# A change to a kernel

A Trainium2 kernel in Tile. Each change is traced through the code before it is run; then its result is given, and at the end why.

## The inputs

From the reference program:

~~~python
D_MODEL = 1024
BATCH = 1
SEQ = 512
DEPTH = 2
N_A = DEPTH // 2
N_B = DEPTH - N_A
MEM_LEN = 256
MEM_HEADS = 4
MEM_HEAD_DIM = D_MODEL // 8
MEM_WIDTH = MEM_HEADS * MEM_HEAD_DIM
CONV_DIM = D_MODEL
CONV_WIDTH = 3
FOX_HEADS = 8
FOX_HEAD_DIM = D_MODEL // FOX_HEADS
FOX_WIDTH = FOX_HEADS * FOX_HEAD_DIM
D_FF = ((8 * D_MODEL // 3 + 255) // 256) * 256
Q_BLOCK = 128
RMS_EPS = 1e-6
NEG_INF = float(np.finfo(np.float32).min)
kernel_name = 'yoco_shortconv_fox_macaron_memory'
_drawn_inputs = setup_inputs
def setup_inputs(seed: int = 0) -> dict:
    key = jax.random.key(seed)
    ks = jax.random.split(key, 20)
    f32 = jnp.float32
    def w(k, shape, fan_in):
        return jax.random.normal(k, shape, f32) * (fan_in ** -0.5)
    def gain(k, shape):
        return 1.0 + 0.02 * jax.random.normal(k, shape, f32)
    a_in_cols = 3 * CONV_DIM + MEM_WIDTH
    b_in_cols = FOX_WIDTH + MEM_WIDTH
    return {
        'x': jax.random.normal(ks[0], (BATCH, SEQ, D_MODEL), f32),
        'mem': jax.random.normal(ks[1], (BATCH, MEM_LEN, D_MODEL), f32),
        'ffn_norm': gain(ks[2], (DEPTH, 2, D_MODEL)),
        'ffn_w_gate_up': w(ks[3], (DEPTH, 2, D_MODEL, 2 * D_FF), D_MODEL),
        'ffn_w_down': w(ks[4], (DEPTH, 2, D_FF, D_MODEL), D_FF),
        'mix_norm': gain(ks[5], (DEPTH, D_MODEL)),
        'mem_norm': gain(ks[6], (D_MODEL,)),
        'mem_w_kv': w(ks[7], (DEPTH, D_MODEL, 2 * MEM_WIDTH), D_MODEL),
        'a_w_in': w(ks[8], (N_A, D_MODEL, a_in_cols), D_MODEL),
        'a_conv_w': w(ks[9], (N_A, CONV_WIDTH, CONV_DIM), CONV_WIDTH),
        'a_w_out': w(ks[10], (N_A, CONV_DIM + MEM_WIDTH, D_MODEL), CONV_DIM + MEM_WIDTH),
        'kv_norm': gain(ks[11], (D_MODEL,)),
        'w_kvf': w(ks[12], (D_MODEL, 2 * FOX_WIDTH + FOX_HEADS), D_MODEL),
        'b_f': jax.random.uniform(ks[13], (FOX_HEADS,), f32, minval=1.0, maxval=6.0),
        'b_w_q': w(ks[14], (N_B, D_MODEL, b_in_cols), D_MODEL),
        'b_w_out': w(ks[15], (N_B, FOX_WIDTH + MEM_WIDTH, D_MODEL), FOX_WIDTH + MEM_WIDTH),
        'final_norm': gain(ks[16], (D_MODEL,)),
    }
def setup_inputs(seed=0):
    import zlib
    import numpy as np
    out = dict(_drawn_inputs(seed))
    spreads = {}
    factors = {'ffn_norm': 3.481, 'mem_norm': 8.0, 'kv_norm': 8.0, 'final_norm': 2.856}
    for name, (base, spread) in spreads.items():
        noise = np.random.default_rng([zlib.crc32(name.encode()), seed]).standard_normal(out[name].shape)
        drawn = base * np.exp(spread * noise) if base else spread * noise
        out[name] = __import__('jax').numpy.asarray(drawn.astype(out[name].dtype))
    for name, factor in factors.items():
        out[name] = (out[name] * factor).astype(out[name].dtype)
    return out
~~~

## The kernel

This version passes the check below. Lines that stand in the diff are not repeated here, as marked.

~~~python
from contextlib import ExitStack
import numpy as np
import concourse.bass as bass
import concourse.tile as tile
from concourse import mybir
from concourse._compat import with_exitstack
F32 = mybir.dt.float32
F32R = mybir.dt.float32r
AF = mybir.ActivationFunctionType
ALU = mybir.AluOpType
AX = mybir.AxisListType
PSUM = bass.MemoryType.PSUM
P = 128
T = 512
D = 1024
KD = D // P
FF = 2816
NF = FF // P
HALVES = [(0, 11), (11, 22)]
ML = 256
MH = 4
NH = 8
# ... lines 23 to 67 stand in the diff
@with_exitstack
def model(ctx: ExitStack, tc: tile.TileContext, A, out):
    nc = tc.nc
    cpool = ctx.enter_context(tc.tile_pool(name="cpool", bufs=1))
    wpool = ctx.enter_context(tc.tile_pool(name="wpool", bufs=2))
    spool = ctx.enter_context(tc.tile_pool(name="spool", bufs=1))
    small = ctx.enter_context(tc.tile_pool(name="small", bufs=4))
    ppool = ctx.enter_context(tc.tile_pool(name="ppool", bufs=1, space=PSUM))
    W = Weights(nc, wpool)
    count = [0]
    def name(s):
        count[0] += 1
        return f"{s}_{count[0]}"
    SLOTS = {"s": 62, "t": 12}
    def slot(tag="s", dt=F32):
        return spool.tile([P, T], dt, tag=tag, name=name(tag), bufs=SLOTS[tag])
# ... lines 84 to 90 stand in the diff
    epst = cpool.tile([P, 1], F32, name="epst")
    ident = cst[:, C_ID : C_ID + P]
    ones = cst[:, C_ONE : C_ONE + P]
    ut = cst[:, C_UT : C_UT + T]
    def mm3(ps, wh, wl, xh, xl, first, last):
        nc.tensor.matmul(ps, wh, xh, start=first, stop=False)
        nc.tensor.matmul(ps, wh, xl, start=False, stop=False)
        nc.tensor.matmul(ps, wl, xh, start=False, stop=last)
    def split(src, hi, lo):
        nc.scalar.activation(hi, src, AF.Copy)
        nc.vector.tensor_tensor(out=lo, in0=src, in1=hi.bitcast(F32), op=ALU.subtract)
    def split_scaled(src, g, hi, lo):
        nc.scalar.activation(hi, src, AF.Copy, scale=g)
        nc.vector.scalar_tensor_tensor(
            out=lo, in0=src, scalar=g, in1=hi.bitcast(F32), op0=ALU.mult, op1=ALU.subtract
# ... lines 106 to 151 stand in the diff
        def add(self, k, x):
            self.hi[k], self.lo[k] = parts()
            g = vec[:, self.col + k : self.col + k + 1]
            split_scaled(x, g, self.hi[k], self.lo[k])
    def chunks(ap):
        for i in range(ap.shape[0]):
            W.add(ap[i])
    def plan_ffn(n):
        for a, b in HALVES:
# ... lines 161 to 193 stand in the diff
        ps = [bank() for _ in range(nb)]
        for half in range(4):
            wh, wl = W.next()
            for b in range(nb):
                c = slice(b * P, (b + 1) * P)
                for i in range(2):
# ... lines 200 to 357 stand in the diff
        w = [vec[:, V_CONV + 3 * ch + i : V_CONV + 3 * ch + i + 1] for i in range(3)]
        nc.scalar.activation(acc, v, AF.Copy, scale=w[2])
        for back, wi in ((1, w[1]), (2, w[0])):
            nc.vector.scalar_tensor_tensor(
                out=acc[:, back:], in0=v[:, : T - back], scalar=wi, in1=acc[:, back:],
                op0=ALU.mult, op1=ALU.add,
            )
        nc.vector.tensor_tensor(out=gc, in0=pb, in1=rb, op=ALU.mult)
# ... lines 366 to 389 stand in the diff
    wf = W.next()
    psf = bank("aux")
    for b in range(TB):
        c = slice(b * P, (b + 1) * P)
        o = psf[:, b * NH : (b + 1) * NH]
        for k in range(KD):
            m = slice(k * NH, (k + 1) * NH)
            mm3(o, kvn.hi[k][:, c], kvn.lo[k][:, c], wf[0][:, m], wf[1][:, m], k == 0, k == KD - 1)
        nc.vector.scalar_tensor_tensor(
            out=z[:, b, :], in0=o, scalar=rkvc[:, b : b + 1], in1=vec[:, V_BF : V_BF + NH],
            op0=ALU.mult, op1=ALU.add,
        )
    nc.vector.scalar_tensor_tensor(out=e, in0=z, scalar=-1.0, in1=z, op0=ALU.mult, op1=ALU.min)
    nc.scalar.activation(e, e, AF.Exp)
    nc.vector.tensor_scalar(out=w1, in0=e, scalar1=1.0, scalar2=None, op0=ALU.add)
    nc.scalar.activation(lw, w1, AF.Ln)
    nc.vector.reciprocal(rw, w1)
    nc.vector.scalar_tensor_tensor(out=dw, in0=w1, scalar=-1.0, in1=e, op0=ALU.add, op1=ALU.subtract)
# ... lines 408 to 478 stand in the diff
        k, n = w.shape[-2] // P, w.shape[-1] // P
        v = w.reshape(*w.shape[:-2], k, P, n, P)
        return np.moveaxis(v, (-2, -3), (-4, -3))
    def pairs(t, per):
        n = t.shape[0]
        v = t.reshape(n // per, per, *t.shape[1:])
        return np.ascontiguousarray(np.moveaxis(v, 1, 2)).reshape(n // per, P, -1)
    def moving(w):
        n = w.shape[1] // T
        v = w.reshape(2, 4, P, n, T).transpose(3, 0, 2, 1, 4)
        return np.ascontiguousarray(v).reshape(2 * n, P, 4 * T)
    def cols(v):
        return np.asarray(v).reshape(-1, P).T
    g = {}
    g["xT"] = np.ascontiguousarray(a["x"][0].T.reshape(KD, P, T).transpose(1, 0, 2))
    g["memT"] = np.ascontiguousarray(a["mem"][0].T.reshape(KD, P, ML).transpose(1, 0, 2))
    gu = tiles(a["ffn_w_gate_up"].reshape(4, D, 2 * FF))
    gu = np.stack([gu[:, :NF], gu[:, NF:]], axis=3)
    g["gu"] = np.ascontiguousarray(gu).reshape(4, NF, P, 2048)
    g["dn"] = np.ascontiguousarray(tiles(a["ffn_w_down"].reshape(4, FF, D))).reshape(4, KD, P, FF)
    mkv = a["mem_w_kv"]
    g["mkv"] = np.stack(
        [np.concatenate([pairs(tiles(mkv[l][:, :T]), 2), moving(mkv[l][:, T:])]) for l in range(2)]
    )
    t = tiles(a["a_w_in"][0])
    order = [24, 25, 26, 27] + [i for c in range(KD) for i in (8 + c, 16 + c, c)]
    g["ain"] = pairs(t[order], 2)
    def outw(w):
        t = tiles(w)
        return np.concatenate([pairs(t[:, :, KD:], 4), pairs(t[:, :, :KD], 2)])
    g["wout"] = np.stack([outw(a["a_w_out"][0]), outw(a["b_w_out"][0])])
    kvf = a["w_kvf"]
    g["wv"] = moving(kvf[:, D : 2 * D])
    g["wf"] = np.ascontiguousarray(kvf[:, 2 * D :].reshape(KD, P, NH).transpose(1, 0, 2)).reshape(P, -1)
    tk, tq = tiles(kvf[:, :D]), tiles(a["b_w_q"][0])
    g["wqm"] = pairs(tq[NH:], 2)
    g["wk"], g["wq"] = pairs(tk, 2), pairs(tq[:NH], 2)
    vec = np.zeros((P, NVEC), f)
    vec[:, V_FFN : V_FFN + 32] = cols(a["ffn_norm"])
    vec[:, V_MIX : V_MIX + 16] = cols(a["mix_norm"])
    vec[:, V_MEM : V_MEM + 8] = cols(a["mem_norm"])
    vec[:, V_KV : V_KV + 8] = cols(a["kv_norm"])
    vec[:, V_FIN : V_FIN + 8] = cols(a["final_norm"])
    vec[:, V_CONV : V_CONV + 24] = a["a_conv_w"][0].reshape(3, KD, P).transpose(2, 1, 0).reshape(P, 24)
    vec[:, V_BF : V_BF + NH] = np.broadcast_to(a["b_f"], (P, NH))
    g["vec"] = vec
    cst = np.zeros((P, NCONST), f)
    cst[:, C_ID : C_ID + P] = np.eye(P)
# ... lines 527 to 536 stand in the diff
    from concourse.bass_utils import run_bass_kernel_spmd
    given = laid_out({k: np.asarray(v) for k, v in inputs.items()})
    nc = bacc.Bacc("TRN2", target_bir_lowering=False, num_devices=1)
    arrays, aps = {}, {}
    for k, v in given.items():
        v = np.ascontiguousarray(v)
        arrays[f"in_{k}"] = v
        aps[k] = nc.dram_tensor(
            f"in_{k}", v.shape, mybir.dt.from_np(v.dtype), kind="ExternalInput"
        ).ap()
    out = nc.dram_tensor("out_0", (P, KD, T), F32, kind="ExternalOutput").ap()
    with tile.TileContext(nc) as tc:
        model(tc, aps, out)
    r = run_bass_kernel_spmd(nc, [arrays], core_ids=[0])
    got = r.results[0]["out_0"]
    return np.ascontiguousarray(got.transpose(1, 0, 2).reshape(D, T).T)[None]
~~~

## The check

Each version is built for the chip and then run in the instruction-level simulator with its race detector on. The run must end, and the outputs must be finite and agree with the reference within bounds. A version can fail by a data race, a semaphore race, a deadlock, NaN or inf, wrong values, a read of memory that it has not written, or a refusal by the build. The simulator fills memory that was never written with NaN and refuses most reads of bytes that still belong to an earlier tile. Tile gives a tile its slot at its first write; tiles of one tag take their slots in the order in which the code first writes them, while other ready work may be reordered; a deadlock over slots is found when the kernel is built.

## Change 1, to the kernel above

~~~diff
--- before.py
+++ after.py
@@ -23,45 +23,52 @@
 TB = T // P
 EPS = 1e-6
 SCALE = P**-0.5
-NEG = float(np.finfo(np.float32).min)
+NEG = -(2.0**126)
 V_FFN, V_MIX, V_MEM, V_KV, V_FIN, V_CONV, V_BF, NVEC = 0, 32, 48, 56, 64, 72, 96, 104
-C_ID, C_ONE, C_UT, NCONST = 0, 128, 256, 768
+C_ID, C_ONE, C_UT, C_MASK, NCONST = 0, 128, 256, 768, 896
 class Weights:
     LOAD, SPLIT = 1, 2
     def __init__(self, nc, pool):
         self.nc, self.pool = nc, pool
         self.todo, self.pieces, self.raw, self.parts = [], [], {}, {}
         self.loaded = self.split = self.used = 0
-    def add(self, ap, widths=(1024, 1024)):
+    def add(self, ap, widths=(1024, 1024), step=2048):
         at = 0
         for w in widths:
-            self.pieces.append((len(self.todo), at, w))
+            self.pieces.append((len(self.todo), at, w, step))
             at += w
         assert at == ap.shape[1]
-        self.todo.append(ap)
-    def _load(self, n):
-        ap = self.todo[n]
+        self.todo.append((ap, step))
+    def load(self):
+        n = self.loaded
+        ap, step = self.todo[n]
         w = ap.shape[1]
         raw = self.pool.tile([P, 2048], F32, tag="wr", name=f"wr{n}", bufs=2)
-        self.nc.sync.dma_start(out=raw[:, :w], in_=ap)
+        for a in range(0, w, step):
+            c = slice(a, min(a + step, w))
+            self.nc.sync.dma_start(out=raw[:, c], in_=ap[:, c])
+            yield
         self.raw[n] = raw
+        self.loaded += 1
     def _split(self, i):
-        n, at, w = self.pieces[i]
+        n, at, w, step = self.pieces[i]
         while self.loaded < min(len(self.todo), n + 1 + self.LOAD):
-            self._load(self.loaded)
-            self.loaded += 1
-        raw = self.raw[n][:, at : at + w]
+            for _ in self.load():
+                pass
+        raw = self.raw[n]
         hi = self.pool.tile([P, 1024], F32R, tag="wh", name=f"wh{i}", bufs=3)
         lo = self.pool.tile([P, 1024], F32R, tag="wl", name=f"wl{i}", bufs=3)
-        self.nc.scalar.activation(hi[:, :w], raw, AF.Copy)
-        self.nc.vector.tensor_tensor(
-            out=lo[:, :w], in0=raw, in1=hi[:, :w].bitcast(F32), op=ALU.subtract
-        )
+        for a in range(0, w, step):
+            c, r = slice(a, min(a + step, w)), slice(at + a, at + min(a + step, w))
+            self.nc.scalar.activation(hi[:, c], raw[:, r], AF.Copy)
+            self.nc.vector.tensor_tensor(
+                out=lo[:, c], in0=raw[:, r], in1=hi[:, c].bitcast(F32), op=ALU.subtract
+            )
         self.parts[i] = (hi, lo)
-    def next(self):
+    def next(self, ahead=SPLIT):
         i = self.used
         self.used += 1
-        while self.split < min(len(self.pieces), i + 1 + self.SPLIT):
+        while self.split < min(len(self.pieces), i + 1 + ahead):
             self._split(self.split)
             self.split += 1
         return self.parts.pop(i)
@@ -84,7 +91,7 @@
     def parts(tag="s"):
         return slot(tag, F32R), slot(tag, F32R)
     def bank(tag="mm", n=T):
-        bufs = {"mm": 6, "aux": 2}[tag]
+        bufs = {"mm": 7, "aux": 1}[tag]
         return ppool.tile([P, n], F32, tag=tag, name=name(tag), bufs=bufs)
     cst = cpool.tile([P, NCONST], F32, name="cst")
     vec = cpool.tile([P, NVEC], F32, name="vec")
@@ -106,46 +113,44 @@
         )
     class Stats:
         def __init__(self, n=T):
-            self.n, self.ss = n, None
-        def add(self, x):
-            n = self.n
+            self.n, self.ss, self.row, self.col = n, None, None, None
+        def add(self, x, c=slice(0, T)):
             sq = slot("t")
-            nc.scalar.activation(sq[:, :n], x, AF.Square)
+            nc.scalar.activation(sq[:, c], x, AF.Square)
             if self.ss is None:
                 self.ss = sq
             else:
                 ss = slot("t")
-                nc.vector.tensor_tensor(
-                    out=ss[:, :n], in0=self.ss[:, :n], in1=sq[:, :n], op=ALU.add
-                )
+                nc.vector.tensor_tensor(out=ss[:, c], in0=self.ss[:, c], in1=sq[:, c], op=ALU.add)
                 self.ss = ss
-        def finish(self):
+        def step1(self, at=0):
             n, nb = self.n, self.n // P
             tot = bank("aux")
             for b in range(nb):
                 nc.tensor.matmul(
                     tot[:, b : b + 1],
-                    self.ss[:, b * P : (b + 1) * P],
+                    self.ss[:, at + b * P : at + (b + 1) * P],
                     ones[:, 0:1],
                     start=True,
                     stop=True,
                 )
             col = small.tile([P, TB], F32, tag="rcol", name=name("rcol"))
             nc.scalar.activation(col[:, :nb], tot[:, :nb], AF.Sqrt, bias=epst, scale=1.0 / D)
-            rc = small.tile([P, TB], F32, tag="rc", name=name("rc"))
-            nc.vector.reciprocal(rc[:, :nb], col[:, :nb])
-            diag = slot("t")
+            self.col = small.tile([P, TB], F32, tag="rc", name=name("rc"))
+            nc.vector.reciprocal(self.col[:, :nb], col[:, :nb])
+            self.diag = slot("t")
             nc.vector.tensor_tensor(
-                out=diag[:, :n].rearrange("p (b c) -> p b c", c=P),
+                out=self.diag[:, :n].rearrange("p (b c) -> p b c", c=P),
                 in0=ident.unsqueeze(1).to_broadcast([P, nb, P]),
-                in1=rc[:, :nb].unsqueeze(2).to_broadcast([P, nb, P]),
+                in1=self.col[:, :nb].unsqueeze(2).to_broadcast([P, nb, P]),
                 op=ALU.mult,
             )
+        def step2(self):
+            n = self.n
             rb = bank("aux")
-            nc.tensor.matmul(rb[:, :n], ones, diag[:, :n], start=True, stop=True)
-            r = small.tile([P, T], F32, tag="r", name=name("r"), bufs=2)
-            nc.scalar.activation(r[:, :n], rb[:, :n], AF.Copy)
-            return r, rc
+            nc.tensor.matmul(rb[:, :n], ones, self.diag[:, :n], start=True, stop=True)
+            self.row = small.tile([P, T], F32, tag="r", name=name("r"), bufs=2)
+            nc.scalar.activation(self.row[:, :n], rb[:, :n], AF.Copy)
     class Normed:
         def __init__(self, col):
             self.col, self.hi, self.lo = col, [None] * KD, [None] * KD
@@ -161,33 +166,44 @@
             chunks(A["gu"][n, a:b])
             for d in range(KD):
                 W.add(A["dn"][n, d][:, a * P : b * P], (6 * P, 5 * P))
+    W.add(A["mkv"][0, 0], step=512)
+    chunks(A["mkv"][0, 1:])
+    chunks(A["mkv"][1])
     plan_ffn(0)
-    chunks(A["mkv"][0])
-    chunks(A["mkv"][1])
     chunks(A["ain"])
     chunks(A["wout"][0])
     plan_ffn(1)
     plan_ffn(2)
     chunks(A["wqm"])
+    chunks(A["wq"][:2])
     chunks(A["wout"][1, :2])
+    chunks(A["wq"][2:])
+    W.add(A["wf"], (KD * NH,))
     chunks(A["wv"])
-    W.add(A["wf"], (KD * NH,))
     chunks(A["wk"])
-    chunks(A["wq"])
     chunks(A["wout"][1, 2:])
     plan_ffn(3)
     X = [slot() for _ in range(KD)]
+    M = [slot() for _ in range(KD // 2)]
+    first = W.load()
     nc.sync.dma_start(out=vec, in_=A["vec"])
-    for k in range(KD):
-        nc.sync.dma_start(out=X[k], in_=A["xT"][:, k, :])
+    next(first)
+    for i, t in enumerate(M):
+        k = slice(2 * i, 2 * i + 2)
+        nc.sync.dma_start(out=t.rearrange("p (a m) -> p a m", m=ML), in_=A["memT"][:, k, :])
+        next(first, None)
+    for _ in first:
+        pass
     nc.sync.dma_start(out=cst, in_=A["cst"])
     nc.vector.memset(epst, EPS)
     def block(w, i):
         return w[0][:, i * P : (i + 1) * P], w[1][:, i * P : (i + 1) * P]
-    def project(nd, n=T):
+    def project(nd, n=T, mid=None):
         w = W.next()
         ps = bank()
         for k in range(KD):
+            if mid and k == 2:
+                mid()
             mm3(ps[:, :n], *block(w, k), nd.hi[k], nd.lo[k], k == 0, k == KD - 1)
         return ps
     def project_tokens(nd, nb):
@@ -200,158 +216,208 @@
                     k, m = 2 * half + i, slice(i * T, (i + 1) * T)
                     mm3(ps[b], nd.hi[k][:, c], nd.lo[k][:, c], wh[:, m], wl[:, m], k == 0, k == KD - 1)
         return ps
-    def ffn(n, x, nd, r, cols, fresh=False):
-        st, nxt = Stats(), [Normed(c) for c in cols]
+    def ffn(n, x, nd, st, cols, fresh=False, tail=None):
+        nst, nxt = Stats(T if tail is None else T // 2), [Normed(c) for c in cols]
         new = list(x)
         for h, (a, b) in enumerate(HALVES):
             m = b - a
             hid = []
             for j in range(m):
-                pg, pu = project(nd), project(nd)
+                begin = st.row is None
+                pg, pu = project(nd), project(nd, mid=st.step1 if begin else None)
+                if begin:
+                    st.step2()
                 t = slot("t")
-                nc.vector.tensor_tensor(out=t, in0=pg, in1=r()[0], op=ALU.mult)
+                nc.vector.tensor_tensor(out=t, in0=pg, in1=st.row, op=ALU.mult)
                 nc.scalar.activation(t, t, AF.Silu)
                 nc.vector.tensor_tensor(out=t, in0=pu, in1=t, op=ALU.mult)
                 hid.append(parts())
                 split(t, *hid[-1])
+            end = h == len(HALVES) - 1
             for d in range(KD):
                 ps = bank()
-                w = None
-                for f in range(m):
-                    if f in (0, 6):
-                        w = W.next()
-                    mm3(ps, *block(w, f % 6), *hid[f], f == 0, f == m - 1)
+                w = [W.next(), W.next(1)]
                 t = slot("t")
-                nc.vector.scalar_tensor_tensor(
-                    out=t, in0=ps, scalar=0.5, in1=r()[0], op0=ALU.mult, op1=ALU.mult
-                )
                 y = slot() if fresh and h == 0 else new[d]
-                nc.vector.tensor_tensor(out=y, in0=new[d], in1=t, op=ALU.add)
+                cs = [slice(0, T)]
+                if tail and end and d == KD - 1:
+                    cs = [slice(0, T // 2), slice(T // 2, T)]
+                for c in cs:
+                    for f in range(m):
+                        hi, lo = hid[f]
+                        mm3(ps[:, c], *block(w[f // 6], f % 6), hi[:, c], lo[:, c], f == 0, f == m - 1)
+                    nc.vector.scalar_tensor_tensor(
+                        out=t[:, c], in0=ps[:, c], scalar=0.5, in1=st.row[:, c], op0=ALU.mult, op1=ALU.mult
+                    )
+                    nc.vector.tensor_tensor(out=y[:, c], in0=new[d][:, c], in1=t[:, c], op=ALU.add)
+                    if end:
+                        for q in nxt:
+                            q.add(d, y)
+                        nst.add(y[:, c], c)
+                    if len(cs) > 1:
+                        tail(new, nst, c)
                 new[d] = y
-                if h == len(HALVES) - 1:
-                    for q in nxt:
-                        q.add(d, y)
-                    st.add(y)
-        return new, st, nxt
-    def out_proj(x, y, cols=None):
-        nk = len(y)
-        st, nxt = Stats(), [Normed(c) for c in cols or []]
-        for d in range(KD):
-            if d % (KD // nk) == 0:
-                w = W.next()
-            o = (d % (KD // nk)) * nk
-            ps = bank()
-            for k in range(nk):
-                mm3(ps, *block(w, o + k), *y[k], k == 0, k == nk - 1)
-            nc.vector.tensor_tensor(out=x[d], in0=x[d], in1=ps, op=ALU.add)
-            if cols is not None:
-                for q in nxt:
-                    q.add(d, x[d])
-                st.add(x[d])
-        return st, nxt
-    def softmax(t, e):
-        nm, s, rs = (small.tile([P, 1], F32, tag=g, name=name(g), bufs=8) for g in ("nm", "su", "rs"))
-        nc.vector.tensor_reduce(out=nm, in_=t, axis=AX.X, op=ALU.max, negate=True)
-        nc.scalar.activation(e, t, AF.Exp, bias=nm, accum_out=s)
-        nc.vector.reciprocal(rs, s)
-        nc.vector.tensor_scalar(out=e, in0=e, scalar1=rs, scalar2=None, op0=ALU.mult)
-    def query(ps, r):
+        return new, nst, nxt
+    class OutProj:
+        def __init__(self, x, y, nk, cols=None):
+            self.x, self.y, self.nk, self.cols = x, y, nk, cols
+            self.st, self.nxt = Stats(), [Normed(c) for c in cols or []]
+            self.w, self.ps, self.done = {}, {}, [0] * KD
+        def run(self, d, upto, ahead=Weights.SPLIT):
+            per = KD // self.nk
+            if d // per not in self.w:
+                self.w[d // per] = W.next(ahead)
+            if d not in self.ps:
+                self.ps[d] = bank()
+            for k in range(self.done[d], upto):
+                wh, wl = block(self.w[d // per], d % per * self.nk + k)
+                mm3(self.ps[d], wh, wl, *self.y[k], k == 0, k == self.nk - 1)
+            self.done[d] = upto
+        def finish(self):
+            for d in range(KD):
+                self.run(d, self.nk)
+                x = self.x[d]
+                nc.vector.tensor_tensor(out=x, in0=x, in1=self.ps[d], op=ALU.add)
+                if self.cols is not None:
+                    for q in self.nxt:
+                        q.add(d, x)
+                    self.st.add(x)
+            return self.st, self.nxt
+    def scaled(ps, scalar, r):
         t = slot("t")
         nc.vector.scalar_tensor_tensor(
-            out=t, in0=ps, scalar=SCALE, in1=r, op0=ALU.mult, op1=ALU.mult
+            out=t, in0=ps, scalar=scalar, in1=r, op0=ALU.mult, op1=ALU.mult
         )
         q = parts()
         split(t, *q)
         return q
-    def mix(es, at, values):
-        ps = None
-        pts = []
-        for b, v in enumerate(values):
-            q0 = at(b)
-            pt = bank()
-            for q in range(q0, TB):
-                nc.tensor.transpose(pt[:, q * P : (q + 1) * P], es[q][:, b * P : (b + 1) * P], ident)
-            p = parts()
-            c = slice(q0 * P, T)
-            split(pt[:, c], p[0][:, c], p[1][:, c])
-            pts.append((c, p))
-        ps = bank()
-        for b, v in enumerate(values):
-            c, p = pts[b]
-            mm3(ps[:, c], *v, p[0][:, c], p[1][:, c], b == 0, b == len(values) - 1)
-        y = parts()
-        split(ps, *y)
-        return y
-    def mem_attention(q, mk, mv):
-        es = []
-        for b in range(TB):
-            c = slice(b * P, (b + 1) * P)
+    def col4(s):
+        return small.tile([P, TB], F32, tag=s, name=name(s), bufs=4)
+    def pipeline(n, project_, scores, turn, values, fill):
+        fill = list(fill)
+        AHEAD = 3
+        def ahead(i):
+            if i < n:
+                project_(i)
+            elif fill:
+                fill.pop(0)()
+        for i in range(AHEAD):
+            ahead(i)
+        scores(0)
+        for i in range(n):
+            ahead(i + AHEAD)
+            if i:
+                values(i - 1)
+            turn(i)
+            if i + 1 < n:
+                scores(i + 1)
+        while fill:
+            fill.pop(0)()
+        values(n - 1)
+    def normalise(es, sums):
+        rs = col4("rs")
+        nc.vector.reciprocal(rs, sums)
+        for b, e in enumerate(es):
+            nc.vector.tensor_scalar(out=e, in0=e, scalar1=rs[:, b : b + 1], scalar2=None, op0=ALU.mult)
+    def mem_heads(q, mk, mv, y):
+        es, pts = {}, {}
+        def scores(h):
+            nm, sums, e, pair = col4("nm"), col4("su"), [], None
+            for b in range(TB):
+                c = slice(b * P, (b + 1) * P)
+                if b % 2 == 0:
+                    ps, t = bank(), slot("t")
+                o = slice(b % 2 * ML, (b % 2 + 1) * ML)
+                mm3(ps[:, o], q[h][0][:, c], q[h][1][:, c], *mk[h], True, True)
+                e.append((ps[:, o], t[:, o]))
+                if b % 2:
+                    nc.vector.tensor_reduce(
+                        out=nm[:, b - 1 : b + 1], in_=ps.rearrange("p (a m) -> p a m", m=ML),
+                        axis=AX.X, op=ALU.max, negate=True,
+                    )
+            for b, (s, t) in enumerate(e):
+                nc.scalar.activation(
+                    t, s, AF.Exp, bias=nm[:, b : b + 1], accum_out=sums[:, b : b + 1]
+                )
+            es[h] = [t for _, t in e]
+            normalise(es[h], sums)
+        def turn(h):
+            pts[h] = []
+            for m in range(ML // P):
+                pt = bank()
+                for b in range(TB):
+                    nc.tensor.transpose(
+                        pt[:, b * P : (b + 1) * P], es[h][b][:, m * P : (m + 1) * P], ident
+                    )
+                pts[h].append(parts())
+                split(pt, *pts[h][-1])
+        def values(h):
             ps = bank()
-            mm3(ps[:, :ML], q[0][:, c], q[1][:, c], *mk, True, True)
-            e = slot("t")
-            softmax(ps[:, :ML], e[:, :ML])
-            es.append(e)
-        return mix(es, lambda b: 0, mv)
-    def late(st):
-        got = []
-        def r():
-            if not got:
-                got.append(st.finish())
-            return got[0]
-        return r
+            for m in range(ML // P):
+                mm3(ps, *block(mv[m], h), *pts[h][m], m == 0, m == ML // P - 1)
+            y[h] = parts()
+            split(ps, *y[h])
+        return scores, turn, values
+    mst, mn = Stats(ML), Normed(V_MEM)
+    for k in range(KD):
+        if k % 2 == 0:
+            both = parts()
+        c = slice(k % 2 * ML, (k % 2 + 1) * ML)
+        mn.hi[k], mn.lo[k] = both[0][:, c], both[1][:, c]
+        split_scaled(M[k // 2][:, c], vec[:, V_MEM + k : V_MEM + k + 1], mn.hi[k], mn.lo[k])
     st, nd = Stats(), Normed(V_FFN)
-    for k in range(KD):
+    def mem_stats():
+        for t in M:
+            mst.add(t)
+        ss = slot("t")
+        nc.vector.tensor_tensor(out=ss[:, :ML], in0=mst.ss[:, :ML], in1=mst.ss[:, ML:], op=ALU.add)
+        mst.ss = ss
+    def next_x(k):
         nd.add(k, X[k])
         st.add(X[k])
-    X, st, (nd,) = ffn(0, X, nd, late(st), [V_MIX])
-    mst = Stats(ML)
-    M = []
-    for k in range(KD):
-        if k % 2 == 0:
-            t2 = slot()
-            nc.sync.dma_start(out=t2.rearrange("p (a m) -> p a m", m=ML), in_=A["memT"][:, k : k + 2, :])
-        M.append(t2[:, (k % 2) * ML : (k % 2 + 1) * ML])
-        mst.add(M[-1])
-    rm, _ = mst.finish()
-    mn = Normed(V_MEM)
-    for k in range(KD):
-        t = slot("t")
-        nc.vector.scalar_tensor_tensor(
-            out=t[:, :ML], in0=M[k], scalar=vec[:, V_MEM + k : V_MEM + k + 1],
-            in1=rm[:, :ML], op0=ALU.mult, op1=ALU.mult,
-        )
-        if k % 2 == 0:
-            both = parts()
-        c = slice((k % 2) * ML, (k % 2 + 1) * ML)
-        mn.hi[k], mn.lo[k] = both[0][:, c], both[1][:, c]
-        split(t[:, :ML], mn.hi[k], mn.lo[k])
-    mk, mv = {}, {}
+    mk, mv = [[None] * MH for _ in range(2)], [[], []]
     for l in range(2):
-        mk[l] = []
+        wait = []
         for h in range(MH):
-            ps = project(mn, ML)
-            both = slot(dt=F32R)
-            mk[l].append((both[:, :ML], both[:, ML:]))
-            split(ps[:, :ML], *mk[l][-1])
-        mv[l] = []
-        for ps in project_tokens(mn, 2):
+            if l == 0 and h == 1:
+                mem_stats()
+            ps = project(mn, ML, mst.step1 if l == 0 and h == 2 else None)
+            wait.append((h, ps))
+            if l == 0 and h == 2:
+                mst.step2()
+            if l == 0 and h < 2:
+                continue
+            if l == 0 and h == 2:
+                for k in range(KD):
+                    nc.sync.dma_start(out=X[k], in_=A["xT"][:, k, :])
+            for i, ps in wait:
+                t, both = slot("t"), slot(dt=F32R)
+                nc.vector.tensor_tensor(out=t[:, :ML], in0=ps[:, :ML], in1=mst.row[:, :ML], op=ALU.mult)
+                mk[l][i] = (both[:, :ML], both[:, ML:])
+                split(t[:, :ML], *mk[l][i])
+            wait = []
+            if l == 1:
+                next_x(h)
+        for b, ps in enumerate(project_tokens(mn, 2)):
             mv[l].append(parts())
-            split(ps, *mv[l][-1])
-    def mem_mixer(l, nd, r):
-        y, last = [], None
-        for h in range(MH + 1):
-            q = query(project(nd), r()[0]) if h < MH else None
+            split_scaled(ps, mst.col[:, b : b + 1], *mv[l][-1])
+    for k in range(MH, KD):
+        next_x(k)
+    X, st, (nd,) = ffn(0, X, nd, st, [V_MIX])
+    def queries(q, nd, st):
+        wait = []
+        def project_(h):
+            wait.append((h, project(nd, mid=st.step1 if h == 1 else None)))
+            if h == 1:
+                st.step2()
             if h:
-                y.append(mem_attention(last, mk[l][h - 1], [block(v, h - 1) for v in mv[l]]))
-            last = q
-        return y
-    r = late(st)
-    out_proj_in = mem_mixer(0, nd, r)
-    yt = []
-    def conv_channels(ch):
-        pc, pu, pb = project(nd), project(nd), project(nd)
+                for i, ps in wait:
+                    q[i] = scaled(ps, SCALE, st.row)
+                wait.clear()
+        return project_
+    def conv_channels(ch, pc, pu, pb):
         gc, v, acc = slot("t"), slot("t"), slot("t")
-        rb = r()[0]
+        rb = st.row
         nc.vector.tensor_tensor(out=gc, in0=pc, in1=rb, op=ALU.mult)
         nc.vector.tensor_tensor(out=v, in0=pu, in1=rb, op=ALU.mult)
         nc.vector.tensor_tensor(out=v, in0=gc, in1=v, op=ALU.mult)
@@ -366,24 +432,33 @@
         nc.vector.tensor_tensor(out=gc, in0=gc, in1=acc, op=ALU.mult)
         yt.append(parts())
         split(gc, *yt[-1])
-    for ch in range(KD):
-        conv_channels(ch)
-    out_proj(X, out_proj_in)
-    st, (nd,) = out_proj(X, yt, [V_FFN + 8])
-    X, st, (nd,) = ffn(1, X, nd, late(st), [V_FFN + 16])
-    X0, r2 = X, late(st)
-    X, st, (nd,) = ffn(2, X, nd, r2, [V_MIX + 8], fresh=True)
-    rkv, rkvc = r2()
-    r = late(st)
-    out_proj(X, mem_mixer(1, nd, r))
-    kvn = Normed(V_KV)
+    q, ym, yt, early = {}, {}, [], []
+    def conv_early():
+        early.append(project(nd))
+        if len(early) == 3:
+            conv_channels(0, *early)
+    pipeline(
+        MH, queries(q, nd, st), *mem_heads(q, mk[0], mv[0], ym), [conv_early] * 4
+    )
+    early.append(None)
+    for ch in range(1, KD):
+        pc = early[3] if ch == 1 else project(nd)
+        conv_channels(ch, pc if pc is not None else project(nd), project(nd), project(nd))
+    OutProj(X, ym, MH).finish()
+    st, (nd,) = OutProj(X, yt, KD, [V_FFN + 8]).finish()
+    X, st, (nd,) = ffn(1, X, nd, st, [V_FFN + 16])
+    X0, st2 = X, st
+    X, st, (nd,) = ffn(2, X, nd, st2, [V_MIX + 8], fresh=True)
+    rkv, rkvc = st2.row, st2.col
+    q, ym, Q, kvn = {}, {}, {}, Normed(V_KV)
+    def fox_query():
+        Q[len(Q)] = scaled(project(nd), SCALE, st.row)
+    pipeline(MH, queries(q, nd, st), *mem_heads(q, mk[1], mv[1], ym), [fox_query] * 4)
     for k in range(KD):
         kvn.add(k, X0[k])
-    V = []
-    for n in range(2):
-        for b, ps in enumerate(project_tokens(kvn, TB)):
-            V.append(slot())
-            nc.scalar.activation(V[-1], ps, AF.Copy, scale=rkvc[:, b : b + 1])
+    OutProj(X, ym, MH).finish()
+    for _ in range(4):
+        fox_query()
     def tiny(s):
         return small.tile([P, TB, NH], F32, tag=s, name=s, bufs=1)
     z, e, w1, lw, dw, rw, lf, cq = (tiny(s) for s in ("z", "ze", "zw", "zl", "zd", "zr", "lf", "cq"))
@@ -408,71 +483,123 @@
     nc.vector.tensor_tensor(out=dw, in0=dw, in1=rw, op=ALU.mult)
     nc.vector.tensor_tensor(out=lw, in0=lw, in1=dw, op=ALU.subtract)
     nc.vector.scalar_tensor_tensor(out=lf, in0=z, scalar=0.0, in1=lw, op0=ALU.min, op1=ALU.subtract)
+    V = []
+    def project_values(n):
+        for b, ps in enumerate(project_tokens(kvn, TB)):
+            V.append(slot())
+            nc.scalar.activation(V[-1], ps, AF.Copy, scale=rkvc[:, b : b + 1])
+    project_values(0)
     psc = bank("aux")
     for b in range(TB):
         nc.tensor.matmul(
             psc[:NH, b * P :], lf[:, b, :], ut[:, : T - b * P], start=b == 0, stop=b == TB - 1
         )
-    cT, sel = slot(), [slot(), slot()]
+    cT, cp, sel, selr = slot("t"), slot(dt=F32R), [slot("t"), slot("t")], parts()
+    nc.vector.memset(cT[:32, :], 0.0)
     nc.scalar.activation(cT[:NH, :], psc[:NH, :], AF.Copy)
+    nc.scalar.activation(cp[:32, :], cT[:32, :], AF.Copy)
+    nc.vector.tensor_tensor(
+        out=cp[32:64, :], in0=cT[:32, :], in1=cp[:32, :].bitcast(F32), op=ALU.subtract
+    )
     for i in range(2):
-        nc.sync.dma_start(out=sel[i][:NH, :], in_=A["sel"][:, i * T : (i + 1) * T])
+        nc.sync.dma_start(out=sel[i][:64, :], in_=A["sel"][:, i * T : (i + 1) * T])
+        nc.scalar.activation(selr[i][:64, :], sel[i][:64, :], AF.Copy)
     pq = bank("aux")
     for b in range(TB):
         nc.tensor.transpose(
             pq[:, b * NH : (b + 1) * NH], cT[:NH, b * P : (b + 1) * P], ident[:NH, :NH]
         )
     nc.scalar.activation(cq.rearrange("p b h -> p (b h)"), pq[:, : TB * NH], AF.Copy)
-    K = []
-    for h in range(NH):
-        ps = project(kvn)
-        K.append(slot())
-        nc.vector.tensor_tensor(out=K[h], in0=ps, in1=rkv, op=ALU.mult)
-    def attend(h, q):
-        kk, vv = parts(), parts()
-        split(K[h], *kk)
-        for b in range(TB):
-            v = V[(h // 4) * TB + b][:, (h % 4) * P : (h % 4 + 1) * P]
-            split(v, vv[0][:, b * P : (b + 1) * P], vv[1][:, b * P : (b + 1) * P])
+    idr, maskr = (small.tile([P, P], F32R, tag=s, name=s, bufs=1) for s in ("idr", "maskr"))
+    nc.scalar.activation(idr, ident, AF.Copy)
+    nc.scalar.activation(maskr, cst[:, C_MASK:], AF.Copy)
+    project_values(1)
+    yt, kk, es, pts = {}, {}, {}, {}
+    S_AT = [(1, 0), (2, 0), (1, P), (0, 0)]
+    P_AT = [(0, 0), (1, 0), (2, 0), (1, 3 * P)]
+    WIDTH = [T, T, 2 * P]
+    def keys(h):
+        kk[h] = scaled(project(kvn), 1.0, rkv)
+    def scores(h):
         pc = bank("aux")
         nc.tensor.matmul(
-            pc, sel[h // 4][:NH, (h % 4) * P : (h % 4 + 1) * P], cT[:NH, :], start=True, stop=True
+            pc, selr[h // 4][:64, h % 4 * P : (h % 4 + 1) * P], cp[:64, :], start=True, stop=True
         )
         ck = slot("t")
         nc.scalar.activation(ck, pc, AF.Copy)
-        es = []
+        mx, nm, sums = col4("mx"), col4("nm"), col4("su")
+        ps, t = [bank() for _ in range(3)], [slot("t") for _ in range(3)]
+        es[h] = []
         for b in range(TB):
-            c, n = slice(b * P, (b + 1) * P), (b + 1) * P
-            ps = bank()
-            mm3(ps[:, :n], q[0][:, c], q[1][:, c], kk[0][:, :n], kk[1][:, :n], True, True)
-            t = slot("t")
-            nc.vector.scalar_tensor_tensor(
-                out=t[:, :n], in0=ps[:, :n], scalar=cq[:, b, h : h + 1], in1=ck[:, :n],
-                op0=ALU.add, op1=ALU.subtract,
+            i, at = S_AT[b]
+            n, c = (b + 1) * P, slice(b * P, (b + 1) * P)
+            s, o = ps[i][:, at : at + n], t[i][:, at : at + n]
+            mm3(s, Q[h][0][:, c], Q[h][1][:, c], kk[h][0][:, :n], kk[h][1][:, :n], True, False)
+            nc.tensor.matmul(s[:, c], idr, maskr, start=False, stop=True)
+            nc.vector.tensor_tensor_reduce(
+                out=o, in0=s, in1=ck[:, :n], scale=1.0, scalar=-3.0e38, op0=ALU.subtract,
+                op1=ALU.max, accum_out=mx[:, b : b + 1],
             )
-            nc.gpsimd.affine_select(
-                out=t[:, c], in_=t[:, c], pattern=[[-1, P]], compare_op=ALU.is_ge,
-                fill=NEG, base=0, channel_multiplier=1,
+            es[h].append(o)
+        nc.vector.tensor_tensor(out=mx, in0=mx, in1=cq[:, :, h], op=ALU.add)
+        nc.vector.tensor_tensor(out=nm, in0=cq[:, :, h], in1=mx, op=ALU.subtract)
+        for b, o in enumerate(es[h]):
+            nc.scalar.activation(o, o, AF.Exp, bias=nm[:, b : b + 1], accum_out=sums[:, b : b + 1])
+        normalise(es[h], sums)
+    def turn(h):
+        pt = [bank() for _ in range(3)]
+        pts[h] = [parts() for _ in range(3)]
+        for i in range(3):
+            for b in range(TB):
+                if P_AT[b][0] == i:
+                    for q in range(b, TB):
+                        at = P_AT[b][1] + (q - b) * P
+                        nc.tensor.transpose(
+                            pt[i][:, at : at + P], es[h][q][:, b * P : (b + 1) * P], ident
+                        )
+            c = slice(0, WIDTH[i])
+            split(pt[i][:, c], pts[h][i][0][:, c], pts[h][i][1][:, c])
+    def values(h):
+        vv = parts()
+        for b in range(TB):
+            c = slice(b * P, (b + 1) * P)
+            v = V[h // 4 * TB + b][:, h % 4 * P : (h % 4 + 1) * P]
+            nc.scalar.activation(vv[0][:, c], v, AF.Copy)
+            nc.gpsimd.tensor_tensor(out=vv[1][:, c], in0=v, in1=vv[0][:, c].bitcast(F32), op=ALU.subtract)
+        ps = bank()
+        for b in range(TB):
+            i, at = P_AT[b]
+            c = slice(at, at + T - b * P)
+            mm3(ps[:, b * P :], *block(vv, b), pts[h][i][0][:, c], pts[h][i][1][:, c], b == 0, b == TB - 1)
+        yt[h] = parts()
+        split(ps, *yt[h])
+    op = OutProj(X, yt, KD, [V_FFN + 24])
+    pipeline(
+        NH, keys, scores, turn, values,
+        [
+            lambda: op.run(0, 4),
+            lambda: op.run(1, 5, 1),
+            lambda: (op.run(0, 6), op.run(1, 6)),
+            lambda: op.run(2, 7, 0),
+        ],
+    )
+    st, (nd,) = op.finish()
+    def tail(x, st, c):
+        st.step1(c.start)
+        st.step2()
+        n = c.stop - c.start
+        for d in range(0, KD, 2):
+            o = slot("t")
+            for i in range(2):
+                nc.vector.scalar_tensor_tensor(
+                    out=o[:, i * n : (i + 1) * n], in0=x[d + i][:, c],
+                    scalar=vec[:, V_FIN + d + i : V_FIN + d + i + 1], in1=st.row[:, :n],
+                    op0=ALU.mult, op1=ALU.mult,
+                )
+            nc.sync.dma_start(
+                out=out[:, d : d + 2, c], in_=o[:, : 2 * n].rearrange("p (a t) -> p a t", t=n)
             )
-            softmax(t[:, :n], t[:, :n])
-            es.append(t)
-        return mix(es, lambda b: b, [block(vv, b) for b in range(TB)])
-    yt, last = [], None
-    for h in range(NH + 1):
-        q = query(project(nd), r()[0]) if h < NH else None
-        if h:
-            yt.append(attend(h - 1, last))
-        last = q
-    st, (nd,) = out_proj(X, yt, [V_FFN + 24])
-    X, st, _ = ffn(3, X, nd, late(st), [])
-    rb, _ = st.finish()
-    for d in range(KD):
-        o = slot("t")
-        nc.vector.scalar_tensor_tensor(
-            out=o, in0=X[d], scalar=vec[:, V_FIN + d : V_FIN + d + 1], in1=rb,
-            op0=ALU.mult, op1=ALU.mult,
-        )
-        nc.sync.dma_start(out=out[:, d, :], in_=o)
+    ffn(3, X, nd, st, [], tail=tail)
 def laid_out(a):
     f = np.float32
     def tiles(w):
@@ -527,10 +654,12 @@
     cst[:, C_ONE : C_ONE + P] = 1.0
     cst[:, C_UT : C_UT + T] = 1.0
     cst[:, C_UT : C_UT + P] = np.triu(np.ones((P, P)))
+    cst[:, C_MASK:] = np.where(np.triu(np.ones((P, P)), 1) > 0, NEG, 0.0)
     g["cst"] = cst
-    sel = np.zeros((NH, NH, P), f)
-    sel[np.arange(NH), np.arange(NH)] = 1.0
-    g["sel"] = sel.reshape(NH, NH * P)
+    sel = np.zeros((64, NH, P), f)
+    for i in range(NH):
+        sel[[i, 32 + i], i] = 1.0
+    g["sel"] = sel.reshape(64, NH * P)
     return g
 def kernel(**inputs):
     import concourse.bacc as bacc
~~~

### Trace

1. The hunks, in order.
 - Constants: `NEG`, `C_MASK`; `cst` grows 768 to 896 columns.
 - `Weights`: generator `load`, `step`, `next(ahead)`; tags `wr` (2), `wh`/`wl` (3).
 - `bank`: mm 7, aux 1.
 - `Stats`: `add(x, c)`, `step1(at)`, `step2`.
 - Weight order: `mkv` first, `wq` divided, `wf` before `wv`.
 - Initial DMAs: `M` first, `X` later.
 - `ffn`: `mid`, two halves of the last output block when `tail` is given.
 - `OutProj`, `pipeline`, `mem_heads` replace the old helpers.
 - Memory K/V are scaled after projection.
 - Convolution and fox queries become fill work.
 - `cp`, `selr`, `idr`, `maskr`; scores packed in 3 banks.
 - `tail` writes the output by halves.
 - Host: mask columns, `sel` of 64 rows.

2. Weight order against use. `mkv[l]` has 2 K chunks and 2 V chunks, so 8 pieces: four `project`, four `project_tokens` halves. `ain` gives 4 query tiles, then (8+c, 16+c, c). The fill takes pc0, pu0, pb0, pc1; channel 1 uses `early[3]`, then projects pu1, pb1. Layer 1 uses 4 `wqm`, 4 `wq`, 4 mem `wout`, 4 `wq`, `wf`, 8 `wv`, 8 `wk`, 8 `wout`, matching the adds.

3. Loader generator. Chunk 0 has width 2048 and step 512: one DMA at `next(first)`, three in the `M` loop, and the fourth trip sets `raw[0]` and `loaded = 1`. Its raw tile is complete before any split.

4. Do `wh`/`wl` deadlock with three slots? In the down projection `W.next()` at i splits through i+2; `W.next(1)` at i+1 has limit i+3, so nothing new. The next d needs i+3 and i+4 after the matmuls of i and i+1. In the last pipeline `run(0,4)` splits p0..p2, `run(1,5,1)` has limit 3, and `run(2,7,0)` has limit 3. In `finish`, d=3 asks for p3..p5 after d=0..2 have finished. Closed.

5. "s" slots, 62. ffn 0: mk 8, mv 8, X 8, nd 16, hid 22 = 62. ffn 2 in its first half: X0 8, new X 8, layer-1 mk/mv 8, nd 16, hid 22 = 62. Fox: X 8, kvn 16, Q 16, V 8, cp and selr 3 = 51; keys 0..2 give 57; `scores(0)` ends kk0 and Q0, 53; keys(3) 55; `turn(0)` 61; `scores(1)` 57; keys(4) 59; `vv` 61; `yt` comes after vv and pts have been read, 55; `turn(1)` 61. The count does not pass 62.

6. PSUM. mm 7 plus aux 1 is 8 banks. Held longest: op.ps[0..2], 3 banks, beside 3 for `turn`. Each aux tile is read before the next one is written. `S_AT` puts b=0 in bank 1 columns 0–127 and b=2 in columns 128–511. Does b=2's start spoil b=0? The Trainium skill's PSUM page says the first matmul of a group clears the written bits, not the data, of the bank; b=0's group has already ended with its mask matmul, so nothing more is added there.

7. Transposed probabilities. b=0 takes bank 0 whole, b=1 bank 1 0–383, b=3 bank 1 384–511, b=2 bank 2 0–255. Widths 512, 512, 256 are exactly what is written, and `values` reads `T - b*P` from the same starts. The mask columns are NEG for key > query, the right triangle, added through an identity.

8. Bias operand. `cT[:32]` is zeroed, 8 rows are written, `cp[:32]` and `cp[32:64]` are then filled, and `sel` has ones at i and 32+i. All 64 rows read have writers. The new GpSimd subtract has only SBUF operands, which suits the skill's PSUM rule for that engine. `tensor_tensor_reduce` has one PSUM tensor input; its builder form cannot be checked from the printed lines.

9. Memory statistics. `mst.add` squares 512 columns, the halves are summed into 256, and `step1` reads columns 0–255 in two blocks. `mst.row` exists before its first use (h=2); `mst.col` before V.

10. `r` with two buffers. rkv and the mixer row are both live until the fox keys and queries end. In ffn 3 its own row and the first tail's row are live; the second tail's row follows the last read of ffn 3's row. No cycle.

11. `Stats.add` with halves. In ffn 3, `end` holds for h=1. For d=0..6, `cs = [slice(0, T)]`, so d=0 sets `self.ss = sq`, and d=1..6 each write a fresh `ss` of 512 columns. Call the one after d=6 S6; it is full. For d=7, `cs = [slice(0, 256), slice(256, 512)]`.
 First trip, c = 0:256: `sq[:, c]` is written; `ss = slot("t")`, call it S7; `out=ss[:, c], in0=self.ss[:, c]` reads S6 columns 0–255 and writes S7 columns 0–255; then `self.ss = ss`. `tail` calls `st.step1(0)`, which reads S7 columns 0–255, all written.
 Second trip, c = 256:512: a new `sq` has columns 256–511 written. Which tile is `self.ss` now?

12. It is S7. The instruction `in0=self.ss[:, c]` reads S7 columns 256–511. Does any line write those columns? S7 is created in the first trip and its only writer is the add over `c = 0:256`. S6, which holds the partial sums for columns 256–511, is no longer named by `self.ss`. `step1`, `step2` and `tail` do not write `ss`. So the read meets bytes that S7 never wrote. The "t" tag has 12 slots, used many times already, so those bytes hold an earlier tile's data.

13. Remaining places. `step1(c.start)` with at=256 reads S8 columns 256–511, which descend from the bad read. The output DMAs cover both halves of every d pair. Space: growth is 512 B in `cst` and 1 KiB in `idr`/`maskr`; small, while the large pools keep their sizes.

14. Weighing. Weight order, slots, banks and packing close. One fault stands: the second half of the last `nst.add` reads columns of an `ss` tile written only in its first half. It depends on no schedule, since the code's only writer of that tile covers 256 columns. The forecast is that the simulator refuses that read as bytes of an earlier tile, before any comparison of values.

Verdict before the run: it reads memory that it has not written, or goes out of bounds (chance of passing: 3 in 100).

### Result

The version read memory that it had not written, or went out of bounds.

~~~text
RuntimeError: Attempt to read data for sbuf tensor t_1452_14239 (id: 2012) accessed memory that's potentially conflicting with
  - t_1438_14056 (line 90, id: 1990)
~~~

## Trying a fix

Steps 11 and 12 found it. `t_1452_14239` (id 2012), the tile read, fits S7; `t_1438_14056` (id 1990, line 90), the earlier owner, is 14 names back, which at four names per block fits the `t` of d=4. A half must update S6 in place.

~~~diff
--- before.py
+++ after.py
@@ -121,5 +121,5 @@
                 self.ss = sq
             else:
-                ss = slot("t")
+                ss = slot("t") if c == slice(0, T) else self.ss
                 nc.vector.tensor_tensor(out=ss[:, c], in0=self.ss[:, c], in1=sq[:, c], op=ALU.add)
                 self.ss = ss
~~~

Both halves now add into S6, whose 512 columns d=6 wrote, so `step1(0)` and `step1(256)` read written columns. S6 stays live through the second `step1`, but S7 and S8 are gone, so the 12 "t" slots should suffice. In-place adds on identical columns occur elsewhere. The remaining risk is the comparison of values, which the refusal prevented: mask, packed scores and late scaling have not yet been judged. Chance of passing: 85 in 100.

The patched version passed the check.

The pass confirms that the refused read is gone and that the values, including the mask, packed scores and late scaling left open by the forecast, agree within the bounds. It was not run on a chip. The patch cures the fault: both halves keep the complete sums. It keeps the split tail and gives up only a fresh sum tile per half. No other printed call passes a part of the columns.

## Why change 1 failed

The rule is the checker's, as the page states it: most reads of bytes that still belong to an earlier tile are refused, this one among them. Before the change `Stats.add` wrote `ss[:, :n]` and `finish` read no further, so every replacement tile was complete for its readers.

A chip would be harmed as well (not run): the code loses the sums of d=0..6 for tokens 256–511, which would be normalised by leftover bytes plus the squares of the last block.

The trace in hindsight. Steps 11 and 12 decided it: they followed `self.ss` from the full tile after d=6 to the half-written one, and found no writer for columns 256–511.

Step 4 has false words: "`run(0,4)` splits p0..p2". The last `keys` call uses `W.next()` with `SPLIT` 2, so p0 and p1 are split there already and `run(0, 4)` splits only p2. Its deadlock conclusion stands.

Step 8 left the form of `tensor_tensor_reduce` open. The build completed, since the failure came in the run, and the patched version keeps the line, so the doubt is settled for the check.

To carry over. When a helper that replaces its accumulator with a fresh tile on each call is changed to take a column slice, follow the accumulator's name through two successive slices and check who wrote the second slice's columns in the tile it then names.
